# A change to a kernel

A Trainium2 kernel in raw Bass. Each change is traced through the code before it is run; then its result is given, and at the end why.

## The inputs

From the reference program:

~~~python
D_MODEL = 1024
BATCH = 1
SEQ = 256
DEPTH = 2
POOL_WINDOWS = (2, 4, 8, 16)
N_POOL_GROUPS = 4
POOL_GROUP_DIM = 64
POOL_WIDTH = N_POOL_GROUPS * POOL_GROUP_DIM
DIFF_HEADS = 6
DIFF_HEAD_DIM = 64
DIFF_V_DIM = 2 * DIFF_HEAD_DIM
DIFF_QK = 2 * DIFF_HEADS * DIFF_HEAD_DIM
DIFF_WIDTH = DIFF_HEADS * DIFF_V_DIM
DIFF_QBLOCK = 128
CONV_CH = 256
CONV_WIDTH = 31
MOBA_HEADS = 6
MOBA_HEAD_DIM = 128
MOBA_WIDTH = MOBA_HEADS * MOBA_HEAD_DIM
MOBA_BLOCK = 256
MOBA_TOPK = 3
MOBA_QCHUNK = 16
MIX_WIDTH = POOL_WIDTH + DIFF_WIDTH
AB_IN = POOL_WIDTH + 2 * DIFF_QK + DIFF_WIDTH
CD_IN = 2 * CONV_CH + 3 * MOBA_WIDTH
D_FF = -(-8 * D_MODEL // (3 * 256)) * 256
N_AB = (DEPTH + 1) // 2
N_CD = DEPTH // 2
EPS = 1e-6
NEG = -1e30
kernel_name = "hybrid_pool_diffattn_conformer_moba_trunk"
_drawn_inputs = setup_inputs
def setup_inputs(seed: int = 0) -> dict:
    key = jax.random.key(seed)
    ks = jax.random.split(key, 20)
    f32 = jnp.float32
    def nrm(k, shape, s):
        return jax.random.normal(k, shape, f32) * s
    return {
        "x": nrm(ks[0], (BATCH, SEQ, D_MODEL), 1.0),
        "norm_mix_g": 1.0 + nrm(ks[1], (DEPTH, D_MODEL), 0.02),
        "norm_ffn_g": 1.0 + nrm(ks[2], (DEPTH, D_MODEL), 0.02),
        "norm_final_g": 1.0 + nrm(ks[3], (D_MODEL,), 0.02),
        "ab_w_in": nrm(ks[4], (N_AB, D_MODEL, AB_IN), D_MODEL ** -0.5),
        "ab_w_out": nrm(ks[5], (N_AB, MIX_WIDTH, D_MODEL), MIX_WIDTH ** -0.5),
        "pool_w": nrm(ks[6], (N_AB, N_POOL_GROUPS, POOL_GROUP_DIM, POOL_GROUP_DIM), POOL_GROUP_DIM ** -0.5),
        "pool_scale": 1.0 + nrm(ks[7], (N_AB, POOL_WIDTH), 0.02),
        "diff_lambda": nrm(ks[8], (N_AB, 4, DIFF_HEAD_DIM), 0.1),
        "diff_subln_g": 1.0 + nrm(ks[9], (N_AB, DIFF_V_DIM), 0.02),
        "cd_w_in": nrm(ks[10], (N_CD, D_MODEL, CD_IN), D_MODEL ** -0.5),
        "cd_w_out": nrm(ks[11], (N_CD, MIX_WIDTH, D_MODEL), MIX_WIDTH ** -0.5),
        "conv_w": nrm(ks[12], (N_CD, CONV_WIDTH, CONV_CH), CONV_WIDTH ** -0.5),
        "conv_b": nrm(ks[13], (N_CD, CONV_CH), 0.02),
        "conv_ln_g": 1.0 + nrm(ks[14], (N_CD, CONV_CH), 0.02),
        "conv_ln_b": nrm(ks[15], (N_CD, CONV_CH), 0.02),
        "ffn_w_gate": nrm(ks[16], (DEPTH, D_MODEL, D_FF), D_MODEL ** -0.5),
        "ffn_w_up": nrm(ks[17], (DEPTH, D_MODEL, D_FF), D_MODEL ** -0.5),
        "ffn_w_down": nrm(ks[18], (DEPTH, D_FF, D_MODEL), D_FF ** -0.5),
    }
def setup_inputs(seed=0):
    import zlib
    import numpy as np
    out = dict(_drawn_inputs(seed))
    spreads = {}
    factors = {'norm_ffn_g': 3.253,
     'norm_final_g': 3.013,
     'pool_scale': 7.182,
     'diff_subln_g': 3.933,
     'conv_b': 5.781,
     'conv_ln_g': 8.0,
     'conv_ln_b': 8.0}
    for name, (base, spread) in spreads.items():
        noise = np.random.default_rng([zlib.crc32(name.encode()), seed]).standard_normal(out[name].shape)
        drawn = base * np.exp(spread * noise) if base else spread * noise
        out[name] = __import__('jax').numpy.asarray(drawn.astype(out[name].dtype))
    for name, factor in factors.items():
        out[name] = (out[name] * factor).astype(out[name].dtype)
    return out
~~~

## The kernel

This version passes the check below. Parts that the changes do not touch are left out, as marked.

~~~python
import math
from contextlib import ExitStack
import concourse.bass as bass
from concourse import mybir
F32 = mybir.dt.float32
F32R = mybir.dt.float32r
BF16 = mybir.dt.bfloat16
ALU = mybir.AluOpType
ACT = mybir.ActivationFunctionType
AX_X = mybir.AxisListType.X
P = 128
HALVES = 2
# ... lines 13 to 17 left out
MASK_MADE = IDENT_MADE + 3
CONSTS_MADE = MASK_MADE + 1 + sum(1 + (w - 1) for w in POOL_WINDOWS)
CONV_SWISHED = 5
SLAB = 2048
# ... lines 22 to 28 stand in the diff
NAT = (4, 5)
NCH = 11
SEVEN_AT = ((3, 6, 8), (3, 6, 8))
SPARE = RAW_SLOTS
EARLY = SPARE + 1
def before(l, i):
    return i - 2 if i - 2 in SEVEN_AT[l] else i - 1
def half_of_acts(l, i):
    return (i + sum(i - 2 >= a for a in SEVEN_AT[l])) % 2
def places():
# ... lines 39 to 45 stand in the diff
        r = min(freed, key=lambda q: freed[q][0])
        _, waits = freed.pop(r)
        counts[r] += 16 if FIRST_SLABS <= n < PARTED else 16 * LOADS
        loads.append((key, r, waits))
        return r, counts[r]
    def prepare(key, r, made):
        place[key] = len(preps)
        preps.append((r, made))
    def free(r, *more):
        freed[r] = (len(preps), [("lo", len(preps))] + list(more))
    def slab(key):
        r, made = load(key)
        prepare(key, r, made)
        if r != EARLY:
            free(r)
    for l in range(2):
        place["mix", l] = len(preps)
        for n in range(NAT[l] + 6):
            slab(("mix", l, n))
        place["out", l] = len(preps)
        for n in range(4):
            slab(("out", l, n))
        spare = [("lo", place["down", 0, NCH - 2] + 1)] if l else []
        for i in range(NCH):
            if i in SEVEN_AT[l]:
                if i == SEVEN_AT[l][0]:
                    freed[SPARE] = (len(preps) + 1, spare + [("forms", l + 1)])
                x, x_made = load(("block", l, i, 0))
                y, y_made = load(("block", l, i + 1, 0))
                z, z_made = load(("block", l, i + 1, 1))
# ... lines 76 to 95 stand in the diff
                continue
            if i - 1 not in SEVEN_AT[l]:
                for n in range(2):
                    slab(("up", l, i, n))
                if i:
                    slab(("down", l, before(l, i)))
        slab(("down", l, NCH - 1))
        freed.pop(SPARE, None)
        place["end", l] = len(preps)
    return loads, preps, place
# ... lines 106 to 114 left out
def trunk(nc, x, x_cols, norm_mix_g, norm_ffn_g, norm_final_g, params_in, slabs, out):
# ... lines 116 to 126 left out
    loads, preps, place = places()
    mix0 = [place["mix", l] for l in range(2)]
    out0 = [place["out", l] for l in range(2)]
    ffn0 = [place["up", l, 0, 0] for l in range(2)]
# ... lines 131 to 134 left out
    def up_slab(l, i):
        return place["up", l, i, 0]
    def down_slab(l, i):
        return place["down", l, i]
    def seven_no(l, i):
        return len(SEVEN_AT[0]) * l + SEVEN_AT[l].index(i)
    def ends_mixed(l, a):
        return l == 0 and a == NCH - 3
    def in_seven(l, i):
        return i in SEVEN_AT[l] or i - 1 in SEVEN_AT[l]
    ctx = ExitStack()
    with ctx:
# ... lines 147 to 150 left out
        raw = sb("raw", [P, RAW_SLOTS, SLAB])
# ... lines 152 to 163 left out
        ident = sb("ident", [P, P])
# ... lines 165 to 223 left out
        SEVEN_COPIED = (("b11", sum_a), ("t2", sum_d), ("t1", sum_b))
        seven_out = (sum_b, sum_c[:, 0:256], sum_a, sum_d)
# ... lines 226 to 251 left out
        raw_loaded = [sem(f"raw_loaded{i}") for i in range(EARLY + 1)]
        block_sum = sem("block_sum")
# ... lines 254 to 257 left out
        forms_ready = sem("forms_ready")
# ... lines 259 to 263 left out
        lo_ready = sem("lo_ready")
# ... lines 265 to 315 left out
        up_done = sem("up_done")
        silu_done = sem("silu_done")
        act_ready = sem("act_ready")
        act_t = sem("act_t")
        summed = sem("summed")
# ... lines 321 to 330 left out
        def raw_of(r, c=slice(0, SLAB)):
            return spare[:, c] if r == SPARE else early[:, c] if r == EARLY else raw[:, r, c]
        def norm_no(st, half=0, b=0):
            return 4 * (st - 1) + 2 * half + b
        SUMS = ("t3", "t2", "t1", "t4")
        sum_of_prep = {place[name, l, a]: 4 * (len(SEVEN_AT[0]) * l + SEVEN_AT[l].index(a)) + n + 1
                       for l in range(2) for a in SEVEN_AT[l] for n, name in enumerate(SUMS)}
# ... lines 338 to 340 left out
        LAST_ACT = (2, half_of_acts(1, NCH - 1))
# ... lines 342 to 346 left out
        def turn_no(l, n):
            return len(TURNED) * l + 4 * (len(SEVEN_AT[0]) if l else 0) + TURNED.index(n) + 1
        def seven_turn_no(l, i, j):
            return len(TURNED) * (l + 1) + 4 * seven_no(l, i) + j + 1
        def turned(j):
            return bank[:, (7, 5, 7, 6)[j], 0:256]
        def sum_no(l, n):
            i, q = divmod(n, 2)
            return (2 * (NCH - len(EDGE)) - 4 * len(SEVEN_AT[0])) * l \
                + 2 * (i - len(EDGE) - 2 * sum(a < i for a in SEVEN_AT[l])) + q + 1
# ... lines 357 to 360 left out
        def _(sp):
            def load(n):
                key, r, free = loads[n]
                for what, count in free or ():
                    sp.wait_ge({"lo": lo_ready, "forms": forms_ready, "sum": block_sum}[what], count)
# ... lines 366 to 386 left out
            def load_seconds():
                for b in range(2):
                    c = slice(b * SLAB // 2, (b + 1) * SLAB // 2)
                    for n in range(FIRST_SLABS, PARTED):
                        key, r, free = loads[n]
                        assert not free
# ... lines 393 to 399 left out
            def load_all(l, part):
                for n, (key, r, free) in enumerate(loads):
                    if key[1] == l and (key[0] if key[0] in ("mix", "out") else "ffn") == part:
# ... lines 403 to 405 left out
                        elif n >= PARTED:
# ... lines 407 to 431 left out
        def _(pool):
# ... lines 433 to 438 left out
            step(nc.gpsimd.memset(ident[:, :], 0.0))
            step(nc.gpsimd.affine_select(out=ident[:, :], in_=ident[:, :], compare_op=ALU.not_equal, fill=1.0,
                                         base=0, pattern=[[-1, P]], channel_multiplier=1))
            assert made[0] == IDENT_MADE
            step(nc.gpsimd.tensor_copy(ident_b[:, :], ident[:, :]))
# ... lines 444 to 454 left out
            for n, (kind, a, b) in enumerate(POWS):
# ... lines 456 to 458 left out
                elif kind == "head":
# ... lines 460 to 464 left out
        def _(act):
# ... lines 466 to 691 left out
            def ffn_act(l):
                U = 2 * NCH * l
                def silu(i, half, p):
                    if half == 0:
                        act.wait_ge(up_done, up_no(l, i))
                    else:
                        act.wait_ge(slab_used, up_slab(l, i) + 2)
                    A(tmp_t[:, p, :], bank[:, 4 + p, 0:256], ACT.Silu).then_inc(silu_done, 1)
                def at_hi_evac(n, p, ip, half):
                    act.wait_ge(act_t, turn_no(l, n))
# ... lines 702 to 724 left out
                def pair_low(i, q):
                    if l == 0 and i == NCH - 1:
                        act.wait_ge(up_done, last_up_no(q))
                    else:
                        act.wait_ge(slab_used, up_slab(l, i) + q + 1)
                    act.wait_ge(act_ready, U + 2 * i + q - 1)
                    b = 4 + 2 * q
                    A(gate_up[:, q, :, :], bank[:, b:b + 2, SEQ:2 * SEQ], ACT.Copy).then_inc(low_copied, 1)
                def gate_silu(n, q):
                    act.wait_ge(summed, sum_no(l, n))
                    A(act_sb[:, q, :], gate_up[:, q, 0, :], ACT.Silu).then_inc(silu_done, 1)
                def act_hi(n, q, ip):
                    act.wait_ge(act_ready, U + n + 1)
# ... lines 738 to 740 left out
                def next_hi(n=1):
                    for _ in range(n):
                        r, made = preps[ahead[0]]
                        if made is None:
                            act.wait_ge(block_sum, sum_of_prep[ahead[0]])
                            act.wait_ge(slab_used, ahead[0] - SLOTS + 1)
                            A(w_hi[:, slot(ahead[0]), :], raw_of(r), ACT.Copy).then_inc(hi_ready, 1)
                        else:
# ... lines 749 to 764 stand in the diff
                    A(forms_hi[:, :, :, :], forms[:, :, :, :], ACT.Copy).then_inc(forms_hi_ready, 1)
                def seven_copy(a, m):
                    name, o = SEVEN_COPIED[m]
                    act.wait_ge(slab_used, place[name, l, a] + 1)
                    if m != 1:
                        act.wait_ge(act_ready, U + 2 * a - 1 + (m == 2))
                    A(o, bank[:, 4, :], ACT.Copy).then_inc(seven_copied, 1)
                def seven_silu(a, j):
                    if j == 1:
                        act.wait_ge(slab_used, place["b22", l, a] + 1)
                    else:
                        act.wait_ge(seven_added, 3 * seven_no(l, a) + (1, 0, 2, 3)[j])
                    if j >= 2:
                        act.wait_ge(act_ready, U + 2 * a + j - 1)
                    A(seven_tmp[j % 2], (bank[:, 4, :] if j == 1 else seven_out[j])[:, 0:256], ACT.Silu)\
                        .then_inc(silu_done, 1)
                def seven_hi(a, j):
                    act.wait_ge(act_t, seven_turn_no(l, a, j))
                    half, ip = SEVEN_HALF[j], half_of_acts(l, a + SEVEN_CHUNK[j])
# ... lines 784 to 795 stand in the diff
                    seven_silu(a, 2)
# ... lines 797 to 806 stand in the diff
                    elif not in_seven(l, i):
                        chunk(i, half_of_acts(l, i))
                last = NCH - 1
                nxt, st = place["end", l], 2 * l + 2
# ... lines 811 to 858 left out
        def _(dve):
# ... lines 860 to 865 left out
            def split_lo(s):
                dve.wait_ge(hi_ready, s + 1)
                c = slice((FIRST_PARTS * 512 if s < FIRST_SLABS else SLAB // 2) if s < PARTED else 0, SLAB)
                V.tensor_tensor(w_lo[:, s % SLOTS, c], raw_of(preps[s][0], c),
                                w_hi[:, s % SLOTS, c].bitcast(F32), ALU.subtract).then_inc(lo_ready, 1)
            def split_lo_half(s, n):
# ... lines 872 to 875 left out
                if n:
                    part.then_inc(lo_ready, 1)
# ... lines 878 to 899 left out
            def norm_rows():
# ... lines 901 to 906 left out
                for half in range(HALVES):
                    dve.wait_ge(pow_done, pow_no("norm", 0, half))
                    last = V.tensor_scalar(rb[:, half, :], ident[:, :], 0.0, rstd[:, half:half + 1], ALU.mult, ALU.add)
# ... lines 910 to 1057 left out
            def prepare():
                dve.wait_ge(params_loaded, 16)
                prod = lam_in[:, :, :].rearrange("p (a b) n -> p a b n", b=2)
                link(V.tensor_tensor(prod[:, :, 0, :], prod[:, :, 0, :], prod[:, :, 1, :], ALU.mult))
                V.reduce_sum(lam_t[:, 0:2], prod[:, :, 0, :], AX_X).then_inc(lam_exp, 1)
                link(V.memset(coef[:, :], 1.0))
                link(V.tensor_scalar(subg[:, :], subg[:, :], 1.0 - LAM_INIT, None, ALU.mult))
                link(V.tensor_scalar(chan_half[:, :, :], chan[:, :, TAPS + 1:TAPS + 3], 0.5, None, ALU.mult))
# ... lines 1066 to 1082 left out
            def mix0_dve():
                split_los(4, 5)
                norm_rows()
                prepare()
# ... lines 1087 to 1232 left out
            def ffn_dve(l):
                U = 2 * NCH * l
                def activate(n, p):
                    dve.wait_ge(silu_done, U + n + 1)
                    V.tensor_tensor(tmp_a[:, p, :], bank[:, 4 + p, 256:512], tmp_t[:, p, :], ALU.mult)\
                        .then_inc(act_ready, 1)
                def at_lo_evac(n, np_, ip, half):
                    dve.wait_ge(at_hi, U + n + 1)
# ... lines 1241 to 1243 left out
                def make_forms():
                    n = KC // 2
                    a11, a12, a21, a22 = (forms[:, h, k:k + n, :] for h in (1, 0) for k in (0, n))
# ... lines 1247 to 1249 left out
                    link(V.tensor_tensor(a22, a21, a22, ALU.add))
                    link(V.tensor_tensor(a21, a11, a21, ALU.subtract))
                    link(V.tensor_tensor(a11, a22, a11, ALU.subtract))
                    V.tensor_tensor(a12, a12, a11, ALU.subtract).then_inc(forms_made, 1)
# ... lines 1254 to 1286 left out
                def pair_sum(i, q):
                    b = 4 + 2 * q
                    if l == 1 and i == NCH - 1:
                        dve.wait_ge(slab_used, up_slab(l, i) + q + 1)
                        V.reduce_sum(gate_up[:, q, :, :], bank[:, b:b + 2, :].rearrange("p m (s t) -> p m t s", s=2),
                                     AX_X).then_inc(summed, 1)
                    else:
                        dve.wait_ge(low_copied, 2 * (len(LOW_AT[0]) if l else 0) + 2 * LOW_AT[l].index(i) + q + 1)
                        V.tensor_tensor(gate_up[:, q, :, :], bank[:, b:b + 2, 0:SEQ], gate_up[:, q, :, :],
                                        ALU.add).then_inc(summed, 1)
                def swiglu(n, q):
                    dve.wait_ge(silu_done, U + n + 1)
                    V.tensor_tensor(act_sb[:, q, :], act_sb[:, q, :], gate_up[:, q, 1, :], ALU.mult)\
                        .then_inc(act_ready, 1)
                def act_lo(n, q, ip):
                    dve.wait_ge(at_hi, U + n + 1)
                    V.tensor_tensor(actT_lo[:, :, 2 * ip + q, :], act_sb[:, q, :].rearrange("p (h t) -> p h t", h=HALVES),
                                    actT_hi[:, :, 2 * ip + q, :].bitcast(F32), ALU.subtract).then_inc(at_lo, 1)
                ahead = [f + 8]
                def next_lo(n=1):
                    for _ in range(n):
# ... lines 1308 to 1330 stand in the diff
                    V.tensor_tensor(forms_lo[:, :, :, :], forms[:, :, :, :], forms_hi[:, :, :, :].bitcast(F32),
                                    ALU.subtract).then_inc(forms_ready, 1)
                def block_add(a, m):
                    raws = place["raw", l, a]
                    for r, made in ((raws[1], raws[2]), (raws[0],), (), (raws[3],))[m]:
                        dve.wait_ge(raw_loaded[r], made)
# ... lines 1337 to 1343 stand in the diff
                    if m == 0:
                        dve.wait_ge(seven_copied, 3 * seven_no(l, a) + 3)
                    o, b = ((sum_b, 6), (sum_a, 5), (sum_d, 6))[m]
                    V.tensor_tensor(o, bank[:, b, :], o, ALU.add).then_inc(seven_added, 1)
                def seven_gate(a, j):
                    n = U + 2 * a + j + 1
                    both = bank[:, 4, :] if j == 1 else seven_out[j]
                    dve.wait_ge(silu_done, n)
                    V.tensor_tensor(seven_out[j][:, 0:256], seven_tmp[j % 2], both[:, 256:512], ALU.mult)\
                        .then_inc(act_ready, 1)
                def seven_act_lo(a, j):
                    dve.wait_ge(at_hi, U + 2 * a + j + 1)
                    half, ip = SEVEN_HALF[j], half_of_acts(l, a + SEVEN_CHUNK[j])
                    hi, lo = (t[:, half, 2 * ip:2 * ip + 2, :].rearrange("p k t -> p (k t)") for t in (actT_hi, actT_lo))
                    V.tensor_tensor(lo, turned(j), hi.bitcast(F32), ALU.subtract).then_inc(at_lo, 1)
                def seven(a):
# ... lines 1360 to 1366 stand in the diff
                    seven_add(a, 1)
# ... lines 1368 to 1386 stand in the diff
                    if i in SEVEN_AT[l]:
                        seven(i)
                    elif not in_seven(l, i):
                        chunk(i, half_of_acts(l, i))
                last = NCH - 1
                nxt, st = place["end", l], 2 * l + 2
                if l == 0:
                    if ends_mixed(l, before(l, last)):
                        split_lo(down_slab(l, before(l, last)))
                    pair_sum(last, 0)
                    split_lo_half(nxt - 1, 0)
                    swiglu(2 * last, 0)
                    split_lo_half(nxt - 1, 1)
                else:
                    split_los(nxt - 1)
                    pair_sum(last, 0)
                    swiglu(2 * last, 0)
                act_lo(2 * last, 0, LAST_ACT[l])
                pair_sum(last, 1)
                swiglu(2 * last + 1, 1)
                act_lo(2 * last + 1, 1, LAST_ACT[l])
# ... lines 1408 to 1439 left out
        def _(pe):
# ... lines 1441 to 1444 left out
            def split_product(o, st_hi, st_lo, mv_hi, mv_lo, first, last, onto=False):
                T.matmul(o, st_hi, mv_lo, start=first, stop=False, skip_group_check=onto)
                T.matmul(o, st_hi, mv_hi, start=False, stop=False, skip_group_check=onto)
                return T.matmul(o, st_lo, mv_hi, start=False, stop=last, skip_group_check=onto)
            def w_part(s, c0, n):
                return w_hi[:, slot(s), c0:c0 + n], w_lo[:, slot(s), c0:c0 + n]
            def unit(s, static, half, b, width=512, slabs=2, release=False, done=None, st=None,
                     midway=None):
                per = KC // slabs
                for k in range(KC):
                    if k == KC // 2 and midway:
                        midway()
                    if st is not None and k % 4 == 0:
                        pe.wait_ge(xt_lo, norm_no(st, half, k // 4) + 1)
                    if k % per == 0:
                        pe.wait_ge(lo_ready, s + k // per + 1)
# ... lines 1461 to 1467 left out
            def first_units():
                def split_done(parted, done, t, k):
                    if t < FIRST_SLABS and k % 4 < FIRST_PARTS:
                        pe.wait_ge(parted, part_no(t, k % 4))
                    elif k % 4 == 0:
                        pe.wait_ge(parted, part_no(t))
                    elif k % 4 == (FIRST_PARTS if t < FIRST_SLABS else 2):
                        pe.wait_ge(done, t + 1)
                for k in range(KC):
                    for u in range(2):
# ... lines 1478 to 1499 left out
                        split_done(part_lo, lo_ready, t, k)
# ... lines 1501 to 1505 left out
            def rstd_rows():
                pe.wait_ge(consts, IDENT_MADE)
                pe.wait_ge(rows_made, 1)
                for half in range(HALVES):
                    last = T.transpose(bank[:, R_BANK, half * P:(half + 1) * P], rb[:, half, :], ident[:, :])
                last.then_inc(rows_t, 1)
            def norm_transposes(st, half, blocks=(0, 1)):
                for b in blocks:
# ... lines 1514 to 1516 left out
                    for k in range(4):
                        last = T.transpose(bank[:, 6 + b, k * P:(k + 1) * P], xn[:, (4 * b + k) * P:(4 * b + k + 1) * P],
                                           ident[:, :])
                    last.then_inc(normed_t, 1)
            def qk_tile(j, sub, b, c, ks=range(KC), release=False):
                s = NAT[0] + 2 * j
                for k in ks:
                    if k % 4 == 0:
                        pe.wait_ge(lo_ready, s + k // 4 + 1)
# ... lines 1526 to 1531 left out
            def qk_pair_tile(j, sub):
                s, n = mix0[1] + NAT[1] + 2 * j, 4 * j + sub
                b = QK_PAIR_BANKS[sub % 2]
                pe.wait_ge(lo_ready, s + 2)
# ... lines 1536 to 1567 left out
            def scores(l, j):
# ... lines 1569 to 1572 left out
                elif l == 0:
# ... lines 1574 to 1614 left out
            def turn_probs(l, j):
                step = 2 if l == 0 else 1
                pe.wait_ge(probs_ready, 3 * l + j + 1)
                for hd in range(2):
                    b = PROB_T_BANKS[j][hd]
                    m = step * hd
                    for i, src in enumerate((p0[:, m, :], p1[:, m, 0:P], p1[:, m, P:2 * P])):
                        last = T.transpose(bank[:, b, i * P:(i + 1) * P], src, ident[:, :])
                    last.then_inc(prob_t, 1)
            def attend(l, j, between=None):
                turn_probs(l, j)
                if between:
                    between()
# ... lines 1628 to 1646 left out
            def y_transposes(j):
                pe.wait_ge(o_ready, j + 1)
                for i in range(4):
                    last = T.transpose(bank[:, Y_BANK[0][j], i * P:(i + 1) * P], o_sb[:, i // 2, i % 2, :], ident[:, :])
                last.then_inc(y_t, 1)
            def rows_product(s, static, half, b, act_hi, act_lo, first, last_slab, slabs=1, release=None):
                pe.wait_ge(lo_ready, s + 1)
                for k in range(2):
                    hi, lo = w_part(static, k * D + b * HALFD, HALFD)
                    last = split_product(bank[:, 2 * half + b, :], act_hi[:, k, :], act_lo[:, k, :],
# ... lines 1657 to 1659 left out
                elif last_slab:
                    last.then_inc(acc_done, 1)
            def out_slab(l, o, half, blocks=(0, 1)):
                k0 = OUT_ROWS[l][o]
                for b in blocks:
                    if (l, k0, half) == (0, 6, 0):
                        pe.wait_ge(y_half_lo, 1)
                    elif k0:
# ... lines 1668 to 1674 left out
            def pool_transposes():
                pe.wait_ge(nat_copied, 4)
                for c in range(2):
                    for half in range(HALVES):
                        last = T.transpose(bank[:, 6, c * 256 + half * P:c * 256 + (half + 1) * P],
                                           u_sb[:, half, c * P:(c + 1) * P], ident[:, :])
# ... lines 1681 to 1689 left out
            def gated_transposes():
                pe.wait_ge(branch_dve, 3)
                for c in range(2):
                    for half in range(HALVES):
                        last = T.transpose(bank[:, 6, c * 256 + half * P:c * 256 + (half + 1) * P],
                                           tmp_a[:, half, c * P:(c + 1) * P], ident[:, :])
                last.then_inc(branch_t, 1)
            def conv_transposes():
                pe.wait_ge(conv_step, 2 * TAPS)
                pe.wait_ge(tile_summed, 12)
                for half in range(HALVES):
                    for c in range(2):
                        last = T.transpose(bank[:, 5, half * 256 + c * P:half * 256 + (c + 1) * P],
                                           conv_acc[:, c, half * P:(half + 1) * P], ident[:, :])
                last.then_inc(branch_t, 1)
            def layer_norm_transposes():
                pe.wait_ge(branch_dve, 4)
                for c in range(2):
                    for half in range(HALVES):
                        last = T.transpose(bank[:, 5, c * 256 + half * P:c * 256 + (half + 1) * P],
                                           ln[:, half, c * P:(c + 1) * P], ident[:, :])
                last.then_inc(branch_t, 1)
            def mix(l):
# ... lines 1713 to 1715 left out
                else:
                    unit(m, m, 0, 4, done=nat_done, st=st)
                    unit(m + 2, m + 2, 0, 5, done=nat_done, midway=lambda: norm_transposes(st, 1))
# ... lines 1719 to 1787 left out
            def ffn(l):
                U, f, e = 2 * NCH * l, ffn0[l], NCH - 1
                def up(i, half, n, static, st=None, midway=None):
                    if n >= 2:
                        pe.wait_ge(act_ready, U + n - 1)
                    unit(up_slab(l, i), static, half, 4 + i,
                         release=half == 1, done=up_done, st=st, midway=midway)
                def transposes(n, p):
                    pe.wait_ge(act_ready, U + n + 1)
                    if n >= 2:
                        pe.wait_ge(at_lo, U + n - 1)
                    for k in range(2):
                        last = T.transpose(bank[:, 6 + p, k * P:(k + 1) * P], tmp_a[:, p, k * P:(k + 1) * P],
                                           ident[:, :])
                    last.then_inc(act_t, 1)
                def down(i, n, static, half, ip, first=False, final=False, between=None, blocks=(0, 1), slabs=1, release=None):
                    pe.wait_ge(at_lo, U + n + 1)
                    for b in blocks:
                        rows_product(down_slab(l, i), static, half, b, actT_hi[:, half, 2 * ip:2 * ip + 2, :],
                                     actT_lo[:, half, 2 * ip:2 * ip + 2, :], first, final, slabs, release)
                        if b == 0 and between:
                            between()
# ... lines 1810 to 1814 left out
                up(1, 0, 1, f + 2, midway=second_half_transposes)
# ... lines 1816 to 1821 left out
                down(0, 0, f + 4, 0, 0, first=True)
                down(0, 2, f + 4, 1, 0, first=True)
                transposes(3, 1)
                def pair(s, static, b, done=None, between=None):
                    pe.wait_ge(lo_ready, s + 1)
                    for m in range(2):
                        if m and between:
                            between()
                        for k in range(KC):
                            hi, _ = w_part(static, 2 * k * P + m * P, P)
                            T.matmul(bank[:, b + m, :], hi, xT[:, k, :, :, :], start=k == 0, stop=False)
                        for k in range(KC):
# ... lines 1834 to 1847 stand in the diff
                        pe.wait_ge(at_lo, U + 2 * i)
                    pair(s + 1, s + 1, 6)
                    for half in halves:
                        down(d, 2 * i - 1, down_slab(l, d), half, half_of_acts(l, d))
                def product(name, a, b, hi, lo, midway=None, onto=False):
                    s, n = place[name, l, a], KC // 2
                    pe.wait_ge(lo_ready, s + 1)
                    for k in range(n):
                        if k == 2 and midway:
                            midway()
                        w1, w2 = w_part(s, k * 512, 512)
                        last = split_product(bank[:, b, :], hi[:, k, :], lo[:, k, :], w1, w2, not onto and k == 0, k == n - 1, onto)
                    last.then_inc(slab_used, 1)
                def seven(a):
                    b, d = a + 1, before(l, a)
                    copied, added = 3 * seven_no(l, a), 3 * seven_no(l, a)
                    n = KC // 2
                    (a11, a12), (_, a22) = (tuple((xT_hi[:, h, k:k + n, :], xT_lo[:, h, k:k + n, :]) for k in (0, n))
# ... lines 1866 to 1893 stand in the diff
                        down(d, 2 * a - 1, down_slab(l, d), half, half_of_acts(l, d))
                    pe.wait_ge(seven_copied, copied + 2)
                    product("t1", a, 4, *s1, onto=True)
                    product("b21", a, 5, *a12)
# ... lines 1898 to 1913 stand in the diff
                    elif not in_seven(l, i):
                        chunk(i, (0,) if l == 0 and i == e - 1 else (0, 1))
                def final_by_tiles(half):
                    a_hi, a_lo = (t[:, half, 2 * LAST_ACT[l]:2 * LAST_ACT[l] + 2, :] for t in (actT_hi, actT_lo))
                    pe.wait_ge(lo_ready, down_slab(l, e) + 1)
                    for k in range(2):
                        pe.wait_ge(at_lo, U + 2 * e + 1 + k)
                        for b in range(2):
                            hi, lo = w_part(down_slab(l, e), k * D + b * HALFD, HALFD)
                            last = split_product(bank[:, 2 * half + b, :], a_hi[:, k, :], a_lo[:, k, :], hi, lo,
                                                 False, k == 1)
                            if k == 1:
# ... lines 1926 to 1933 stand in the diff
                final_by_tiles(0)
                if l == 0:
                    c = e - 1 if ends_mixed(l, d) else e - 2
                    down(c, 2 * e - 1, down_slab(l, c), 1, half_of_acts(l, c), slabs=3)
                    down(d, 2 * e - 1, down_slab(l, d), 1, half_of_acts(l, d))
                    norm_transposes(st + 1, 0, (0,))
                    down(e, 2 * e + 1, down_slab(l, e), 1, LAST_ACT[l], final=True,
                         between=lambda: norm_transposes(st + 1, 0, (1,)))
                else:
                    down(d, 2 * e - 1, down_slab(l, d), 1, half_of_acts(l, d), blocks=(0,))
                    down(e, 2 * e + 1, down_slab(l, e), 1, LAST_ACT[l], final=True, blocks=(0,))
                    down(d, 2 * e - 1, down_slab(l, d), 1, half_of_acts(l, d), blocks=(1,))
                    a_hi, a_lo = (t[:, 1, 2 * LAST_ACT[l]:2 * LAST_ACT[l] + 2, :] for t in (actT_hi, actT_lo))
                    for c in (0, 256):
                        for k in range(2):
                            hi, lo = w_part(down_slab(l, e), k * D + HALFD + c, 256)
# ... lines 1950 to 1958 left out
def kernel(**inputs):
    import numpy as _np
    import concourse.bacc as _bacc
# ... lines 1962 to 1984 left out
    for l in range(2):
# ... lines 1986 to 1996 left out
        gate, up, down = (a[k][l] for k in ("ffn_w_gate", "ffn_w_up", "ffn_w_down"))
        def block(i, j):
            return columns(4 * j, 4, (gate, 256 * i, 256), (up, 256 * i, 256))
        for key, _, _ in places()[0]:
# ... lines 2001 to 2004 left out
            elif key[0] == "block" and key[1] == l:
                slabs.append(block(*key[2:]))
            elif key[0] == "down" and key[1] == l:
                slabs.append(rows(down, 256 * key[2]))
    def pieces(n):
# ... lines 2010 to 2016 stand in the diff
        arrays[f"in_{name}"] = t
        args.append(nc.dram_tensor(f"in_{name}", t.shape, _mybir.dt.from_np(t.dtype), kind="ExternalInput").ap())
    args.append(nc.dram_tensor("out", a["x"].shape, _mybir.dt.float32, kind="ExternalOutput").ap())
# ... lines 2020 to 2022 left out
~~~

## The check

Each version is built for the chip and then run in the instruction-level simulator with its race detector on. The run must end, and the outputs must be finite and agree with the reference within bounds. A version can fail by a data race, a semaphore race, a deadlock, NaN or inf, wrong values, a read of memory that it has not written, or a refusal by the build. The simulator fills memory that was never written with NaN and refuses most reads of bytes that still belong to an earlier tile. The race detector takes semaphore waits and drains, with what follows from them, as order. Queue order serves between TensorE's matmuls and transposes, except in the row-tile case below; on another engine it does not order a compute instruction's write after an earlier compute instruction's read, whatever the distance. It also counts as data races, when nothing orders them, two engines on one PSUM bank and 32-partition quadrant, reads included; two matmuls from different row tiles of one tiling mode into one bank and quadrant; and two Pool instructions in which different Q7 cores both read or both write the same 16 partitions, the cores being counted from each operand's start partition. A wait on an engine's compute instruction covers its earlier compute instructions. Most reads of SBUF or PSUM bytes last written under another tensor's name are refused, padding included.

## Change 1, to the kernel above

~~~diff
--- before.py
+++ after.py
@@ -22,7 +22,7 @@
 PARTED = 4
 FIRST_SLABS = 2
 FIRST_PARTS = 3
-RAW_SLOTS = 3
+RAW_SLOTS = 5
 SLOTS = 6
 LOADS = 2
 OUT_ROWS = ((2, 0, 4, 6), (2, 4, 6, 0))
@@ -39,7 +39,6 @@
     loads, preps, place = [], [], {}
     counts = [0] * (EARLY + 1)
     freed = {r: (0, []) for r in range(RAW_SLOTS)}
-    freed[EARLY] = (0, [])
     units = 0
     def load(key):
         n = len(loads)
@@ -76,20 +75,20 @@
                 d, d_made = load(("down", l, before(l, i)))
                 prepare(("b11", l, i), x, x_made)
                 prepare(("t3", l, i), y, None)
-                prepare(("t2", l, i), y, None)
+                prepare(("t2", l, i), x, None)
                 prepare(("down", l, before(l, i)), d, d_made)
                 free(d)
                 e, e_made = load(("block", l, i, 1))
                 place["raw", l, i] = ((x, x_made), (y, y_made), (z, z_made), (e, e_made))
-                prepare(("t1", l, i), x, None)
-                free(x)
+                prepare(("t1", l, i), y, None)
+                free(y)
                 d, d_made = load(("down", l, i + 1))
                 prepare(("b21", l, i), e, e_made)
                 prepare(("b22", l, i), z, z_made)
                 free(z)
                 free(e, ("sum", 4 * units + 4))
-                prepare(("t4", l, i), y, None)
-                free(y)
+                prepare(("t4", l, i), x, None)
+                free(x)
                 prepare(("down", l, i + 1), d, d_made)
                 free(d)
                 units += 1
@@ -749,16 +748,19 @@
                             split_hi(ahead[0])
                         ahead[0] += 1
                 def chunk(i, p):
+                    next_hi(2)
+                    if i == 2:
+                        forms_split()
                     pair_low(i, 0)
-                    next_hi()
                     gate_silu(2 * i, 0)
                     next_hi()
-                    if i == 2:
-                        forms_split()
                     act_hi(2 * i, 0, p)
                     pair_low(i, 1)
-                    next_hi()
+                    if i + 1 in SEVEN_AT[l]:
+                        next_hi()
                     gate_silu(2 * i + 1, 1)
+                    if i + 1 in SEVEN_AT[l]:
+                        next_hi()
                     act_hi(2 * i + 1, 1, p)
                 def forms_split():
                     act.wait_ge(forms_made, l + 1)
@@ -784,12 +786,17 @@
                     A(actT_hi[:, half, 2 * ip:2 * ip + 2, :].rearrange("p k t -> p (k t)"), turned(j),
                       ACT.Copy).then_inc(at_hi, 1)
                 def seven(a):
-                    seven_copy(a, 0)
+                    if a - 2 in SEVEN_AT[l]:
+                        next_hi()
+                        seven_copy(a, 0)
+                        next_hi(2)
+                    else:
+                        next_hi()
+                        seven_copy(a, 0)
+                    next_hi()
+                    seven_copy(a, 1)
                     next_hi(3)
-                    seven_copy(a, 1)
-                    next_hi(2)
                     seven_copy(a, 2)
-                    next_hi()
                     seven_silu(a, 0)
                     next_hi()
                     seven_silu(a, 1)
@@ -797,10 +804,9 @@
                     seven_hi(a, 0)
                     seven_hi(a, 1)
                     seven_hi(a, 2)
+                    seven_silu(a, 3)
                     next_hi()
-                    seven_silu(a, 3)
                     seven_hi(a, 3)
-                    next_hi()
                 for i in range(2, NCH - 1):
                     if i in SEVEN_AT[l]:
                         seven(i)
@@ -1308,23 +1314,34 @@
                         split_lo(ahead[0])
                         ahead[0] += 1
                 def chunk(i, p):
-                    a = i + 1 if i + 1 in SEVEN_AT[l] else None
+                    if i + 1 in SEVEN_AT[l]:
+                        chunk_before_seven(i, p, i + 1)
+                        return
                     next_lo()
-                    if a:
-                        block_add(a, 0)
                     pair_sum(i, 0)
+                    next_lo()
                     swiglu(2 * i, 0)
-                    next_lo()
-                    if a:
-                        block_add(a, 1)
                     act_lo(2 * i, 0, p)
                     if i == 2:
                         split_forms()
                     pair_sum(i, 1)
+                    next_lo()
                     swiglu(2 * i + 1, 1)
+                    act_lo(2 * i + 1, 1, p)
+                def chunk_before_seven(i, p, a):
+                    block_add(a, 0)
                     next_lo()
-                    if a:
-                        block_add(a, 2)
+                    block_add(a, 1)
+                    pair_sum(i, 0)
+                    next_lo()
+                    swiglu(2 * i, 0)
+                    block_add(a, 2)
+                    act_lo(2 * i, 0, p)
+                    if i == 2:
+                        split_forms()
+                    pair_sum(i, 1)
+                    next_lo()
+                    swiglu(2 * i + 1, 1)
                     act_lo(2 * i + 1, 1, p)
                 def split_forms():
                     dve.wait_ge(forms_hi_ready, l + 1)
@@ -1337,7 +1354,7 @@
                     if m == 2:
                         dve.wait_ge(block_sum, 4 * seven_no(l, a) + 2)
                     x, y, z, e = (raw_of(r) for r, _ in raws)
-                    o, p, q = ((y, z, y), (y, y, x), (x, z, y), (y, e, y))[m]
+                    o, p, q = ((y, z, y), (x, y, x), (y, z, x), (x, e, x))[m]
                     V.tensor_tensor(o, p, q, ALU.add if m == 1 else ALU.subtract).then_inc(block_sum, 1)
                 def seven_add(a, m):
                     dve.wait_ge(slab_used, place[("t1", "b21", "t4")[m], l, a] + 1)
@@ -1360,7 +1377,7 @@
                     b = a + 2 if a + 2 in SEVEN_AT[l] else None
                     next_lo(2)
                     block_add(a, 3)
-                    next_lo(3)
+                    next_lo(4)
                     seven_add(a, 0)
                     next_lo()
                     seven_gate(a, 0)
@@ -1368,19 +1385,18 @@
                     seven_gate(a, 1)
                     seven_gate(a, 2)
                     seven_act_lo(a, 0)
-                    next_lo()
+                    if b:
+                        block_add(b, 0)
                     seven_act_lo(a, 1)
                     seven_act_lo(a, 2)
                     if b:
-                        block_add(b, 0)
+                        block_add(b, 1)
                     seven_add(a, 2)
+                    next_lo()
                     seven_gate(a, 3)
-                    next_lo()
-                    if b:
-                        block_add(b, 1)
-                    seven_act_lo(a, 3)
                     if not ends_mixed(l, a):
                         next_lo()
+                    seven_act_lo(a, 3)
                     if b:
                         block_add(b, 2)
                 for i in range(2, NCH - 1):
@@ -1834,14 +1850,24 @@
                             _, lo = w_part(static, 2 * k * P + m * P, P)
                             last = T.matmul(bank[:, b + m, 0:SEQ], lo, xT_hi[:, :, k, :], start=False, stop=k == KC - 1)
                     last.then_inc(done or slab_used, 1)
+                def turn(a, j):
+                    pe.wait_ge(act_ready, U + 2 * a + j + 1)
+                    for k in range(2):
+                        last = T.transpose(turned(j)[:, k * P:(k + 1) * P], seven_out[j][:, k * P:(k + 1) * P],
+                                           ident[:, :])
+                    last.then_inc(act_t, 1)
+                def last_turn(a):
+                    return lambda: turn(a, 3)
                 def chunk(i, halves=(0, 1)):
                     s, d = up_slab(l, i), before(l, i)
                     paired = i - 1 not in EDGE and not in_seven(l, i - 1)
                     if paired:
                         pe.wait_ge(summed, sum_no(l, 2 * i - 2))
+                    elif i - 2 in SEVEN_AT[l]:
+                        pe.wait_ge(act_ready, U + 2 * i - 2)
                     else:
                         pe.wait_ge(act_ready, U + 2 * i - 1)
-                    pair(s, s, 4)
+                    pair(s, s, 4, between=last_turn(i - 2) if i - 2 in SEVEN_AT[l] else None)
                     if paired:
                         pe.wait_ge(summed, sum_no(l, 2 * i - 1))
                     else:
@@ -1866,28 +1892,16 @@
                                             for h in (1, 0))
                     (s2, s4), (s3, s1) = (tuple((forms_hi[:, h, k:k + n, :], forms_lo[:, h, k:k + n, :]) for k in (0, n))
                                           for h in (1, 0))
-                    def turn(j):
-                        pe.wait_ge(act_ready, U + 2 * a + j + 1)
-                        for k in range(2):
-                            last = T.transpose(turned(j)[:, k * P:(k + 1) * P], seven_out[j][:, k * P:(k + 1) * P],
-                                               ident[:, :])
-                        last.then_inc(act_t, 1)
-                    def turns(*js):
-                        def turn_all():
-                            for j in js:
-                                turn(j)
-                        return turn_all
                     if d == a - 1:
                         pe.wait_ge(summed, sum_no(l, 2 * a - 2))
+                        product("b11", a, 4, *a11)
+                        pe.wait_ge(forms_ready, l + 1)
+                        pe.wait_ge(summed, sum_no(l, 2 * a - 1))
                     else:
                         pe.wait_ge(act_ready, U + 2 * a - 2)
-                    product("b11", a, 4, *a11)
-                    pe.wait_ge(forms_ready, l + 1)
-                    if d == a - 1:
-                        pe.wait_ge(summed, sum_no(l, 2 * a - 1))
-                    else:
+                        product("b11", a, 4, *a11, midway=last_turn(a - 2))
                         pe.wait_ge(at_lo, U + 2 * a)
-                    product("t3", a, 6, *s3)
+                    product("t3", a, 6, *s3, onto=False)
                     pe.wait_ge(seven_copied, copied + 1)
                     product("t2", a, 4, *s2, onto=True)
                     for half in range(HALVES):
@@ -1898,16 +1912,16 @@
                     pe.wait_ge(seven_copied, copied + 3)
                     product("b22", a, 4, *s4, onto=True)
                     pe.wait_ge(seven_added, added + 1)
-                    product("t4", a, 6, *a22, midway=turns(0), onto=True)
-                    turn(1)
+                    product("t4", a, 6, *a22, midway=lambda: turn(a, 0), onto=True)
+                    turn(a, 1)
                     pe.wait_ge(at_lo, U + 2 * a + 1)
-                    turn(2)
+                    turn(a, 2)
                     down(b, 2 * a, down_slab(l, b), 0, half_of_acts(l, b))
                     if ends_mixed(l, a):
                         pe.wait_ge(at_lo, U + 2 * a + 2)
-                        pair(up_slab(l, e), up_slab(l, e), 4, up_done, turns(3))
+                        pair(up_slab(l, e), up_slab(l, e), 4, up_done, last_turn(a))
                     else:
-                        down(b, 2 * a + 1, down_slab(l, b), 1, half_of_acts(l, b), between=turns(3))
+                        down(b, 2 * a + 1, down_slab(l, b), 1, half_of_acts(l, b))
                 for i in range(2, e):
                     if i in SEVEN_AT[l]:
                         seven(i)
@@ -1926,8 +1940,8 @@
                                 last.then_inc(acc_done, 1)
                 d, used = before(l, e), up_done if l == 0 else slab_used
                 if not ends_mixed(l, d):
-                    pe.wait_ge(act_ready, U + 2 * e - 1)
-                    pair(up_slab(l, e), up_slab(l, e), 4, used)
+                    pe.wait_ge(act_ready, U + 2 * e - 2)
+                    pair(up_slab(l, e), up_slab(l, e), 4, used, last_turn(d))
                 pe.wait_ge(at_lo, U + 2 * e)
                 pair(up_slab(l, e) + 1, up_slab(l, e) + 1, 6, used)
                 down(d, 2 * e - 1, down_slab(l, d), 0, half_of_acts(l, d))
@@ -2010,7 +2024,7 @@
         return (0, 256, 512, 1024, 1536, 1792, SLAB) if n == 0 else (0, 512, 1024, 1536, 1792, SLAB) if n < FIRST_SLABS else (0, SLAB // 2, SLAB)
     a["slabs"] = _np.stack([_np.concatenate([t[:, c0:c1].reshape(-1) for c0, c1 in zip(pieces(n), pieces(n)[1:])])
                             for n, t in enumerate(slabs)])
-    nc = _bacc.Bacc("TRN2", target_bir_lowering=False, num_devices=1)
+    nc = _bacc.Bacc("TRN2", target_bir_lowering=False, num_devices=1, dynamic_dma_scratch_size=512)
     arrays, args = {}, []
     for name in _INS:
         t = _np.ascontiguousarray(a[name])
~~~

### Trace

1. The diff in order.
 - `RAW_SLOTS` goes from 3 to 5, so SPARE is 5 and EARLY is 6. EARLY leaves the free list.
 - `places()`: t2 and t4 are now prepared from raw slot x, and t1 from y. The frees swap with them.
 - ACT `chunk` and `seven`: the `next_hi` calls move (semaphores `hi_ready`, `block_sum`, `at_hi`).
 - DVE `chunk` and `seven`: the `next_lo` and `block_add` calls move, and the operands of `block_add` change.
 - PE: `turn` is hoisted, and turn 3 moves into the next pair or b11 product.
 - DMA scratch is cut to 512.

2. Slots. `raw` grows by 2 × 2048 × 4 B = 16 KiB per partition, and the scratch setting shrinks. The total cannot be formed, since most allocations are left out. The first five loads take fresh slots 0 to 4, so `assert not free` holds for loads 2 and 3.

3. Operand algebra.
 - m0: y = z−y = T3.
 - m1: x = y+x = T2.
 - m2: y = z−x = T1.
 - m3: x = e−x.
 The values match the old ones, and the slots match t3=y, t2=x, t1=y, t4=x. The values stay right.

4. Slab numbers from `places()`, relative to f, with sevens at 3, 6 and 8:
 - up0 0-1, up1 2-3, down0 4, up2 5-6, down1 7.
 - Seven(3): b11 8, t3 9, t2 10, down2 11, t1 12, b21 13, b22 14, t4 15, down4 16.
 - up5 17-18, down3 19.
 - Seven(6): b11 20, t3 21, t2 22, down5 23, t1 24, b21 25, b22 26, t4 27, down7 28.
 - Seven(8): b11 29, t3 30, t2 31, down6 32, t1 33, b21 34, b22 35, t4 36, down9 37.
 - up10 38-39, down8 40, down10 41.

5. DVE counts, with `ahead = [f + 8]`.
 - `chunk_before_seven(2)` splits 8, 9, 10.
 - Seven(3) splits 2+4+1+1+1 = 9 slabs, 11 to 19.
 - Chunk 5 splits 20 to 22, and seven(6) splits 23 to 31.
 The totals equal the old ones.

6. Where does ACT's `ahead` start? Its line is left out, but the passing code fixes it.
 - If it were f+7: old DVE `chunk(2)` opens with `next_lo()` on slab 8, before `pair_sum`. Old ACT would make hi 8 only after `gate_silu`, which waits on that `pair_sum`. The old kernel would hang.
 - If it were f+9: the old `next_hi` between `seven_silu(6,0)` and `seven_silu(6,1)` would be slab 30, t3 of seven(8). That waits on `block_add(8,0)`, which old DVE issued after `seven_act_lo(6,2)`. That too would hang.
 - With f+8 that call is slab 29, a plain b11. The start is therefore f+8.

7. New ACT counts.
 - `chunk(2)`: `next_hi(2)`, one, then two because 3 is in SEVEN_AT. Five slabs: 8 to 12.
 - Seven(3), else branch: 1, copy 0, 1, copy 1, 3, copy 2, silu 0, 1, silu 1, later 1. Seven slabs: 13 to 19.
 - `chunk(5)`: 20 to 24.
 - Seven(6): 4 is not in SEVEN_AT, so the else branch runs. 25, copy 0, 26, copy 1, 27 28 29, copy 2, silu 0, and then slab 30.

8. Chunk 2 first, for a hang. Hi 9 waits for block_sum 1, and DVE opens with `block_add(3,0)`. Hi 10 waits for sum 2, made after lo 8. Hi 12 waits for sum 3, made after `swiglu(4,0)`, whose silu is earlier on ACT. No cycle there.

9. Seven(6), slab 30. Does anything let this `next_hi` proceed? `preps[30]` has `made is None`, so ACT runs `act.wait_ge(block_sum, sum_of_prep[ahead[0]])`. For l=0, a=8 the index is 2, so the value is 4·2+0+1 = 9. Before `block_add(8,0)` the count is 8, the last being m3 of seven(6). The ninth increment comes only from `block_add(b, 0)` in DVE `seven(6)`. The DVE order there is `seven_add(a,1)`, `seven_gate(a,1)`, `seven_gate(a,2)`, `seven_act_lo(a,0)`, then `block_add(b,0)`.

10. Can DVE get there? `seven_gate(6,1)` does `dve.wait_ge(silu_done, n)` with n = U+12+1+1 = U+14, raised by `seven_silu(6,1)`. ACT issues that directly after the `next_hi` on slab 30. `seven_act_lo(6,0)` further waits on `at_hi` U+13, from `seven_hi(6,0)`, also later on ACT. So ACT waits for DVE's ninth block sum, and DVE waits for ACT's next silu. No other engine increments `block_sum` or `silu_done` in the printed lines, and the counters are cumulative, so no earlier value satisfies them. The cycle closes in layer 0 on every schedule.

11. Same-engine order on DVE, in `chunk_before_seven`. m0 writes y and m1 reads y. Between them stands only lo 8, which waits for hi 8, and hi 8 does not depend on m0. Only m2 has a `block_sum` wait. The Trainium skill's VectorE page says queue order alone does not make a same-engine read after write safe without a semaphore, though one intervening op removed the staleness it measured. m2 also writes y after lo 9 read it. Its wait for sum 2 names m1, which stands before lo 9, and `swiglu`'s silu does not depend on lo 9. By the stated rule a write after a read is unordered here. The old m1 (`y` = y+x, in place) also wrote `y` directly after lo 9 read `y`, and that version passes, so how the detector weighs this is not certain here. It remains a possible data race.

12. PE turn 3. In `chunk(5)` the pair on banks 4 and 5 calls turn 3 of seven(3) into bank 6 halfway. Its wait, act_ready U+10, needs DVE `seven_gate(3,3)`, which depends on silu 3 and lo 18. Hi 18 comes earlier on ACT. This part advances.

13. Weighing. The hang in seven(6) follows from printed waits and a start value forced by the passing code, and no schedule avoids it. The DVE ordering gaps come earlier in time and could be reported as a race, but old code with a similar adjacency passes. The forecast is a deadlock: ACT at t3 of block 8 against DVE at `seven_gate(6,1)`.

Verdict before the run: it deadlocks (chance of passing: 4 in 100).

### Result

The version failed with a data race.

~~~text
RaceCondition: Single-core race (core 0)
READ(raw) without proper synchronization with prior op WRITE(raw) which is DVE instruction #172, but this READ is only synchronized with DVE instructions through #169.
Prior Instruction I-1717 : DVE TensorTensor wait:S[raw_loaded4]>=160 out=[dt.float32@raw_set+6144:[[10240, 128], [1, 2048]]] in=[dt.float32@raw_set+8192:[[10240, 128], [1, 2048]], dt.float32@raw_set+6144:[[10240, 128], [1, 2048]]] op=AluOpType.subtract  update:S[block_sum]++1
Current Instruction I-1721 : DVE TensorTensor wait:S[raw_loaded2]>=144 out=[dt.float32@raw_set+4096:[[10240, 128], [1, 2048]]] in=[dt.float32@raw_set+6144:[[10240, 128], [1, 2048]], dt.float32@raw_set+4096:[[10240, 128], [1, 2048]]] op=AluOpType.add  update:S[block_sum]++1
~~~

## Trying a fix

Step 11: I-1717 is m0 writing y (slot 3, offset 6144), DVE #172; I-1721 is m1 reading it, ordered only through #169. The moved `block_add` calls and new operands need waits on prior sums and splits. Steps 9 and 10's `next_hi` must also move.

~~~diff
--- before.py
+++ after.py
@@ -799,5 +799,4 @@
                     seven_copy(a, 2)
                     seven_silu(a, 0)
-                    next_hi()
                     seven_silu(a, 1)
                     seven_silu(a, 2)
@@ -805,4 +804,5 @@
                     seven_hi(a, 1)
                     seven_hi(a, 2)
+                    next_hi()
                     seven_silu(a, 3)
                     next_hi()
@@ -1352,6 +1352,7 @@
                     for r, made in ((raws[1], raws[2]), (raws[0],), (), (raws[3],))[m]:
                         dve.wait_ge(raw_loaded[r], made)
-                    if m == 2:
-                        dve.wait_ge(block_sum, 4 * seven_no(l, a) + 2)
+                    if m:
+                        dve.wait_ge(block_sum, 4 * seven_no(l, a) + m)
+                        dve.wait_ge(lo_ready, place[("b11", "t3", "t2")[m - 1], l, a] + 1)
                     x, y, z, e = (raw_of(r) for r, _ in raws)
                     o, p, q = ((y, z, y), (x, y, x), (y, z, x), (x, e, x))[m]
~~~

Each later block sum now waits for the previous sum and for the split that last read its output slot; all those stand earlier on DVE, so the waits cannot hang. Slab 30 is prepared after `seven_hi(6, 2)`, when `block_add(8, 0)` can run, and before `lo` 30 needs it. Slab totals stay equal. The risk is a further race at turn 3 or in left-out tails, which the first stop hid. Chance of passing: 77 in 100.

The patched version passed the check.

The run confirms that the patched version passes; it was not run on a chip. The patch cures the race and keeps the new operands, slots and turn 3. It also takes out the cycle of steps 9 and 10, which no run reached. It moves `next_hi` in each `seven`, though only `seven(6)` needs it, so slabs 18 and 39 lose their place before `seven_silu(a, 1)`. The `lo_ready` wait and that move were not tested alone.

## Why change 1 failed

The check takes waits and drains, not queue order, as order between a DVE write and a later DVE read. Before the change the `next_lo` between the first two adds split t3. ACT copies t3 only after `act.wait_ge(block_sum, ...)`, so DVE's `hi_ready` wait carried that order. The change put b11 there, whose copy needs no block sum.

The Trainium skill's VectorE page agrees that a read after a write on this engine needs a semaphore, but reports one intervening op removing the staleness it measured. One stands here, so harm on a chip is unclear.

The trace in hindsight. Step 11 found the pair. The old write of y after lo 9's read, which it brings in, is at most of the kind of its second gap, a write after a read, and unlike the new m2 the old m1 also read y, in place. Step 13 wrongly let that comparison excuse the new read after a write.

Step 13 noted that the gap is met earlier, in chunk 2, yet ranked the later hang first.

Steps 7 to 10 recount correctly: slab 30 in `seven(6)` waits for a ninth `block_sum` that stands behind `seven_silu(6, 1)`. The failing run stopped before that point, so the deadlock rests on the trace. The patched version has no such cycle, since its `next_hi` on slab 30 comes after `seven_hi(6, 2)`.

To carry over. When instructions on one queue other than TensorE's are reordered, find the wait or drain that orders each access after an earlier write of the same bytes, and each write after an earlier read. Check whether that order came only indirectly through an instruction that used to stand between them.
